# A change to a kernel

A Trainium2 kernel in Tile. Each change is traced through the code before it is run; then its result is given, and at the end why.

## The reference

~~~python
import numpy as np
def setup_inputs():
    N, E, D = 512, 65536, 1024
    return {
        "features": np.random.randn(N, D).astype(np.float32),
        "src": np.random.randint(0, N, size=(E,)).astype(np.int64),
        "dst": np.random.randint(0, N, size=(E,)).astype(np.int64),
        "w": np.random.randn(D, D).astype(np.float32),
    }
def reference(features, src, dst, w):
    N, D = features.shape
    src_feat = features[src]
    msg = src_feat @ w
    out = np.zeros((N, D), dtype=np.float32)
    np.add.at(out, dst, msg)
    return out.astype(np.float32)
import numpy as _np_drawn
_drawn = setup_inputs
def setup_inputs():
    _np_drawn.random.seed(125018694)
    return _drawn()
~~~

## The kernel

This version passes the check below.

~~~python
from contextlib import ExitStack
import concourse.bass as bass
import concourse.tile as tile
from concourse import bass_utils, mybir
from concourse._compat import with_exitstack
from concourse.masks import make_identity
F32 = mybir.dt.float32
F16 = mybir.dt.float16
BF16 = mybir.dt.bfloat16
F8 = mybir.dt.float8e5
I32 = mybir.dt.int32
I16 = mybir.dt.int16
Alu = mybir.AluOpType
Act = mybir.ActivationFunctionType
DR = mybir.MatmulPerfMode.DoubleRow
P = 128
N = 512
D = 1024
E = 65536
NT = E // P
NS = N // P
ND = D // P
LANES = 4
KR = 32
BK = 4
BT = LANES * BK
NB = NT // BT
NG = NT // LANES
WD, WS = 64, 32
NW = WS + WD
FAR = -(2.0 ** 32)
UNIT = 2.0 ** 14
CHUNKS = (32, 64, 96, 160, 160)
def count_in_full(ctx, tc, sb, ring, psum, raw, f_sb, w_sb, ident, out):
    nc = tc.nc
    ft_sb = sb.tile([P, ND, NS, P], F16, name="ft_sb")
    h_sb = sb.tile([P, NS, D], F16, name="h_sb")
    for i in range(NS):
        ps = psum.tile([P, ND, P], F16, name="ft_ps", tag="bank")
        for m in range(ND):
            nc.tensor.transpose(ps[:, m, :], f_sb[:, i, m * P : (m + 1) * P], ident[:])
        nc.vector.tensor_copy(ft_sb[:, :, i, :], ps[:])
        for h in range(2):
            ps = psum.tile([P, 512], F32, name="h_ps", tag="bank")
            for m in range(ND):
                nc.tensor.matmul(
                    ps[:], ft_sb[:, m, i, :], w_sb[:, m, h * 512 : (h + 1) * 512], start=(m == 0), stop=(m == ND - 1)
                )
            nc.vector.tensor_copy(h_sb[:, i, h * 512 : (h + 1) * 512], ps[:])
    W = 4
    wide = sb.tile([P, N], I16, name="wide")
    nc.gpsimd.iota(wide[:], pattern=[[1, N]], base=0, channel_multiplier=0)
    zero = sb.tile([P, N], BF16, name="zero")
    nc.vector.memset(zero[:], 0.0)
    full = [psum.tile([P, N], F32, name=f"full{i}", tag="bank") for i in range(NS)]
    for i in range(NS):
        nc.tensor.matmul(full[i][:], zero[:, 0:P], zero[:], start=True, stop=False, skip_group_check=True)
    key = sb.tile([P, 2, W], I16, name="key")
    hot = sb.tile([P, 2, W, N], BF16, name="hot")
    with tc.For_i(0, NT, W) as t:
        nc.vector.tensor_copy(key[:, 0, :], raw[:, 1, bass.ds(t, W), 0])
        nc.vector.tensor_copy(key[:, 1, :], raw[:, 0, bass.ds(t, W), 0])
        for a in range(2):
            nc.vector.tensor_tensor(
                hot[:, a],
                wide[:].unsqueeze(1).broadcast_to([P, W, N]),
                key[:, a].unsqueeze(2).broadcast_to([P, W, N]),
                op=Alu.is_equal,
            )
        for u in range(W):
            for i in range(NS):
                nc.tensor.matmul(
                    full[i][:], hot[:, 0, u, 256 * (i // 2) + i % 2 : 256 * (i // 2) + 256 : 2], hot[:, 1, u, :],
                    start=False, stop=False, skip_group_check=True,
                )
    whole = sb.tile([P, N], I32, name="whole")
    part = sb.tile([P, N], I32, name="part")
    c16 = sb.tile([P, 2, NS, N], F16, name="c16")
    for i in range(NS):
        nc.tensor.matmul(full[i][:], zero[:, 0:P], zero[:], start=False, stop=True, skip_group_check=True)
        nc.vector.tensor_copy(whole[:], full[i][:])
        nc.vector.tensor_scalar(part[:], whole[:], 255, None, op0=Alu.bitwise_and)
        nc.vector.tensor_copy(c16[:, 0, i, :], part[:])
        nc.vector.tensor_scalar(part[:], whole[:], 8, None, op0=Alu.logical_shift_right)
        nc.vector.tensor_copy(c16[:, 1, i, :], part[:])
    for b in range(NS):
        o_sb = ring.tile([P, D], F32, name="o_full", tag="o_sb")
        for h in range(2):
            ps = [psum.tile([P, 512], F32, name=f"part_ps{a}", tag="bank") for a in range(2)]
            for a in range(2):
                for i in range(NS):
                    nc.tensor.matmul(
                        ps[a][:], c16[:, a, i, b * P : (b + 1) * P], h_sb[:, i, h * 512 : (h + 1) * 512],
                        start=(i == 0), stop=(i == NS - 1),
                    )
            o = o_sb[:, h * 512 : (h + 1) * 512]
            nc.vector.tensor_copy(o, ps[0][:])
            nc.vector.scalar_tensor_tensor(o, ps[1][:], 256.0, o, op0=Alu.mult, op1=Alu.add)
        nc.sync.dma_start(out[b * P : (b + 1) * P, :], o_sb[:])
@with_exitstack
def kernel_body(
    ctx: ExitStack,
    tc: tile.TileContext,
    features: bass.AP,
    src: bass.AP,
    dst: bass.AP,
    w: bass.AP,
    out: bass.AP,
):
    nc = tc.nc
    sb = ctx.enter_context(tc.tile_pool(name="sb", bufs=1))
    ring = ctx.enter_context(tc.tile_pool(name="ring", bufs=4))
    acc = ctx.enter_context(tc.tile_pool(name="acc", bufs=1, space=bass.MemoryType.PSUM))
    psum = ctx.enter_context(tc.tile_pool(name="psum", bufs=7, space=bass.MemoryType.PSUM))
    def bank(name, dtype=F32, cols=512):
        return psum.tile([P, cols], dtype, name=name, tag="bank")
    order = ExitStack()
    order.enter_context(tc.manual_schedule())
    v = nc.vector
    raw = sb.tile([P, 2, NT, 4], I16, name="raw")
    src_v = src.rearrange("(p j) -> p j", p=P)
    dst_v = dst.rearrange("(p j) -> p j", p=P)
    for lo, hi in ((0, 32), (32, 128), (128, NT)):
        nc.sync.dma_start(raw[:, 0, lo:hi], dst_v[:, lo:hi].bitcast(I16))
        nc.sync.dma_start(raw[:, 1, lo:hi], src_v[:, lo:hi].bitcast(I16))
    f_sb = sb.tile([P, NS, D], F16, name="f_sb")
    w_sb = sb.tile([P, ND, D], F16, name="w_sb")
    def load_f(a):
        nc.gpsimd.dma_start(
            f_sb[:, 2 * a : 2 * a + 2, :],
            features[256 * a : 256 * a + 256, :].rearrange("(p b) d -> p b d", b=2),
        )
    def load_w(h):
        nc.gpsimd.dma_start(
            w_sb[:, 4 * h : 4 * h + 4, :],
            w[512 * h : 512 * h + 512, :].rearrange("(m p) d -> p m d", p=P),
        )
    lane_row = sb.tile([P, 1], I16, name="lane_row")
    nc.gpsimd.iota(lane_row[:], pattern=[[0, 1]], base=0, channel_multiplier=1)
    ident = sb.tile([P, P], F16, name="ident")
    make_identity(nc, ident[:])
    ones = sb.tile([P, 1], F32, name="ones")
    nc.gpsimd.memset(ones[:], 1.0)
    blank = sb.tile([P, 512], BF16, name="blank")
    v.memset(blank[:], 0.0)
    junk = bank("junk")
    def warm(n):
        for _ in range(n):
            nc.tensor.matmul(junk[:], blank[:, 0:P], blank[:], start=True, stop=True)
    wkey = sb.tile([P, 3, 3], I16, name="wkey")
    codes = sb.tile([P, 3, KR], BF16, name="codes")
    code_t = sb.tile([P, 3, KR], BF16, name="code_t")
    v.memset(codes[:], 0.0)
    for j in range(2):
        v.tensor_scalar(
            wkey[:, :, j], lane_row[:].broadcast_to([P, 3]), 2 * j, 3,
            op0=Alu.logical_shift_right, op1=Alu.bitwise_and,
        )
    v.tensor_scalar(wkey[:, 0, 2:3], lane_row[:], 4, 1, op0=Alu.logical_shift_right, op1=Alu.bitwise_and)
    v.tensor_scalar(wkey[:, 1, 2:3], wkey[:, 0, 2:3], 2.0, None, op0=Alu.add)
    v.tensor_copy(wkey[:, 2, 2:3], wkey[:, 0, 2:3])
    def code(o, keys, k):
        v.tensor_scalar(o, keys, float(k), FAR, op0=Alu.not_equal, op1=Alu.mult)
    for k in range(4):
        code(codes[:, 0:2, k : k + 17 : 8], wkey[:, 0:2, :], k)
        code(codes[:, 2, 4 + k : 13 + k : 8], wkey[:, 2, 0:2], k)
        code(codes[:, 2, 20 + k : 21 + k], wkey[:, 2, 2:3], k % 2)
        v.memset(codes[:, 0:2, 24 + k : 25 + k], 60.0 * 256.0 ** k)
    v.memset(codes[:, 2, 28:29], 1.0)
    v.transpose(code_t[:].rearrange("p g w -> p (g w)"), codes[:].rearrange("p g r -> p (g r)"))
    warm(10)
    x16 = sb.tile([P, 2, NT], I16, name="x16")
    odd = sb.tile([P, 2, NT], I16, name="odd")
    top = sb.tile([P, NT], I16, name="top")
    byte = sb.tile([P, NT], BF16, name="byte")
    todo = []
    ready = [0]
    def do(n):
        for _ in range(min(n, len(todo))):
            op, z = todo.pop(0)
            op()
            ready[0] = z or ready[0]
    def then(op, z=None):
        todo.append((op, z))
    def bits(o, x, sh, m):
        then(lambda: v.tensor_scalar(o, x, sh, m, op0=Alu.logical_shift_right, op1=Alu.bitwise_and))
    def mac(o, a, s, b):
        then(lambda: v.scalar_tensor_tensor(o, a, s, b, op0=Alu.mult, op1=Alu.add))
    def lin(o, a, s, b):
        then(lambda: v.tensor_scalar(o, a, float(s), float(b), op0=Alu.mult, op1=Alu.add))
    dig = sb.tile([P, 4, 2, NT], I16, name="dig")
    rows = sb.tile([P, NG, P], BF16, name="rows")
    def prep(lo, n):
        c = slice(lo, lo + n)
        z = (lo + n) // BK
        feat = ring.tile([P, n // BK, KR, BK], BF16, name="feat", tag="feat", bufs=2, padded_shape=[P, max(CHUNKS) // BK, KR, BK])
        def by4(x):
            return x.rearrange("p (g t) -> p g t", t=BK)
        def hot4(k):
            then(lambda: v.tensor_scalar(
                feat[:, :, k : KR : 4, :].rearrange("p g j t -> p j g t"),
                dig[:, :, :, c].rearrange("p j a (g t) -> p (j a) g t", t=BK),
                float(k), None, op0=Alu.is_equal))
        then(lambda: v.tensor_copy(x16[:, :, c], raw[:, :, c, 0]))
        for j in range(3):
            bits(dig[:, j, :, c], x16[:, :, c], 3 + 2 * j, 3)
        bits(dig[:, 3, :, c], x16[:, :, c], 1, 3)
        bits(odd[:, :, c], x16[:, :, c], 0, 1)
        bits(top[:, c], x16[:, 1, c], 8, 1)
        hot4(0)
        mac(top[:, c], top[:, c], 2.0, odd[:, 1, c])
        hot4(1)
        mac(top[:, c], odd[:, 0, c], 4.0, top[:, c])
        hot4(2)
        lin(byte[:, c], top[:, c], 12, 4)
        hot4(3)
        mac(feat[:].bitcast(I16)[:, :, 28, :], by4(dig[:, 3, 1, c]), 1024.0, by4(byte[:].bitcast(I16)[:, c]))
        def turn(g0, g1):
            then(lambda: v.transpose(
                rows[:, g0:g1, :].rearrange("p g e -> p (g e)").bitcast(I32),
                feat[:, g0 - lo // BK : g1 - lo // BK].rearrange("p g r t -> p (g r t)").bitcast(I32)
                .rearrange("p (g r t) -> p g t r", r=KR, t=2),
            ), g1)
        for g0 in range(lo // BK, z, 8):
            turn(g0, min(g0 + 8, z))
    hot = [None] * NB
    def score(b):
        ps = [psum.tile([P, BK, NW], F32, name=f"score{l}", tag="bank", padded_shape=[P, BK, 128]) for l in range(LANES)]
        for k in range(BK):
            for l in range(LANES):
                r = slice(KR * l, KR * l + KR)
                nc.tensor.matmul(
                    ps[l][:, k, :], rows[r, b * BK + k, :], code_t[r].rearrange("r g w -> r (g w)"), start=True, stop=True
                )
        return ps
    def clip(b, ps):
        hot[b] = [ring.tile([P, BK, NW], I32, name=f"hot{l}", tag="hot", bufs=16) for l in range(LANES)]
        for l in range(LANES):
            if l % 2 == 0 or (b % 4 == 1 and l == 3) or b < 2:
                nc.scalar.activation(hot[b][l][:], ps[l][:], Act.Relu)
            else:
                v.tensor_scalar(hot[b][l][:], ps[l][:], 0.0, None, op0=Alu.max)
                do(2)
    cnt = acc.tile([P, 256], F32, name="cnt", tag="cnt", padded_shape=[P, 512])
    def count(b):
        for l in range(LANES):
            o8 = hot[b][l][:].rearrange("p k w -> p (k w)").bitcast(F8).rearrange("p (k c) -> p k c", k=BK)
            for k in range(0, BK, 2):
                nc.tensor.matmul(
                    cnt[:],
                    o8[:, k : k + 2, 4 * WD : 4 * NW],
                    o8[:, k : k + 2, 0 : 4 * WD],
                    start=(b == 0 and l == 0 and k == 0),
                    stop=(b == NB - 1 and l == LANES - 1 and k == BK - 2),
                    perf_mode=DR,
                )
    lo = 0
    for n in CHUNKS:
        prep(lo, n)
        lo += n
    def need(z):
        while ready[0] < z:
            do(1)
    AHEAD = 2
    for b in range(NB + AHEAD):
        if b < NB:
            need((b + 1) * BK)
            clip(b, score(b))
        if b >= AHEAD:
            count(b - AHEAD)
        if b == 14:
            go = sb.tile([1, 1], I16, name="go")
            nc.gpsimd.tensor_copy(go[:], x16[0:1, 0, NT - 1 : NT])
            load_f(0)
            load_f(1)
            load_w(0)
            load_w(1)
    v_i = sb.tile([P, 256], I32, name="v_i")
    v.tensor_scalar(v_i[:], cnt[:], UNIT, None, op0=Alu.mult)
    c_sb = sb.tile([P, NS, 2, 256], F16, name="c_sb")
    sums = sb.tile([P, 9], F32, name="sums")
    for i in range(NS):
        for j in range(2):
            k = 3 * i + 12 * j
            dig_i = sb.tile([P, 256], I32, name=f"dig{i}{j}")
            if k == 21:
                v.tensor_scalar(dig_i[:], v_i[:], k, None, op0=Alu.logical_shift_right)
            else:
                v.tensor_scalar(dig_i[:], v_i[:], k, 7, op0=Alu.logical_shift_right, op1=Alu.bitwise_and)
            nc.scalar.activation(
                c_sb[:, i, j, :], dig_i[:], Act.Copy, accum_out=sums[:, 2 * i + j : 2 * i + j + 1]
            )
    v.tensor_reduce(sums[:, 8:9], cnt[:], axis=mybir.AxisListType.X, op=Alu.max)
    v.tensor_scalar(sums[:, 8:9], sums[:, 8:9], 2.0**24 / UNIT, 2.0**20, op0=Alu.is_ge, op1=Alu.mult)
    rs = sb.tile([P, 1], F32, name="rs")
    v.tensor_reduce(rs[:], sums[:], axis=mybir.AxisListType.X, op=Alu.add)
    at_ps = [bank(f"at{m}") for m in range(ND - 1)]
    at_ps.append(acc.tile([P, 512], F32, name="at_last", tag="cnt"))
    for i in range(NS):
        for m in range(ND):
            nc.tensor.matmul(
                at_ps[m][:], f_sb[:, i, m * P : (m + 1) * P], c_sb[:, i].rearrange("p j c -> p (j c)"),
                start=(i == 0), stop=(i == NS - 1),
            )
    at_sb = sb.tile([P, ND, 2, 2, P], F16, name="at_sb")
    for m in range(ND):
        (v.tensor_copy if m % 2 else nc.scalar.copy)(at_sb[:, m].rearrange("p j b c -> p (j b c)"), at_ps[m][:])
    out_v = out.rearrange("(b p two) d -> two b p d", p=P, two=2)
    flag = sb.tile([1, 1], I32, name="flag")
    for n, (j, b) in enumerate(((0, 0), (0, 1), (1, 0), (1, 1))):
        o_sb = ring.tile([P, D], F32, name="o_sb", tag="o_sb")
        for h in range(2):
            c = slice(h * 512, h * 512 + 512)
            ps = bank("o_ps")
            for m in range(ND):
                nc.tensor.matmul(ps[:], at_sb[:, m, j, b, :], w_sb[:, m, c], start=(m == 0), stop=(m == ND - 1))
            (nc.scalar.copy if h == 0 else v.tensor_copy)(o_sb[:, c], ps[:])
            nc.sync.dma_start(out_v[j, b, :, c], o_sb[:, c])
        if n == 0:
            tot_ps = psum.tile([1, 1], F32, name="tot_ps", tag="bank", padded_shape=[P, 512])
            nc.tensor.matmul(tot_ps[:], rs[:], ones[:], start=True, stop=True)
            v.tensor_scalar(flag[:], tot_ps[:], float(E), None, op0=Alu.not_equal)
    order.close()
    over = nc.values_load(flag[0:1, 0:1], min_val=0, max_val=1)
    with tc.If(over > 0):
        count_in_full(ctx, tc, sb, ring, psum, raw, f_sb, w_sb, ident, out)
_INS = ['features', 'src', 'dst', 'w']
_OUTS = [((512, 1024), 'float32')]
def kernel(**inputs):
    import numpy as _np
    import concourse.bacc as _bacc
    import concourse.tile as _tile
    from concourse import mybir as _mybir
    from concourse.bass_utils import run_bass_kernel_spmd as _run
    nc = _bacc.Bacc("TRN2", target_bir_lowering=False, num_devices=1)
    arrays, args = {}, []
    for name in _INS:
        a = _np.ascontiguousarray(inputs[name])
        if a.dtype.kind in "iu":
            a = a.astype(_np.int64)
        arrays[f"in_{name}_dram"] = a
        args.append(nc.dram_tensor(f"in_{name}_dram", a.shape, _mybir.dt.from_np(a.dtype), kind="ExternalInput").ap())
    for i, (shape, dtype) in enumerate(_OUTS):
        dt = _mybir.dt.from_np(_np.dtype(dtype))
        args.append(nc.dram_tensor(f"out_{i}_dram", shape, dt, kind="ExternalOutput").ap())
    with _tile.TileContext(nc) as tc:
        kernel_body(tc, *args)
    r = _run(nc, [arrays], core_ids=[0])
    got = tuple(r.results[0][f"out_{i}_dram"] for i in range(len(_OUTS)))
    return got[0]
~~~

## The check

Each version is built for the chip and then run in the instruction-level simulator with its race detector on. The run must end, and the outputs must be finite and agree with the reference within bounds. A version can fail by a data race, a semaphore race, a deadlock, NaN or inf, wrong values, a read of memory that it has not written, or a refusal by the build. The simulator fills memory that was never written with NaN and refuses most reads of bytes that still belong to an earlier tile. Tile gives a tile its slot at its first write; tiles of one tag take their slots in the order in which the code first writes them, while other ready work may be reordered; a deadlock over slots is found when the kernel is built. The race detector takes semaphore waits and drains, with what follows from them, as order. Queue order serves between TensorE's matmuls and transposes, except in the row-tile case below; on another engine it does not order a compute instruction's write after an earlier compute instruction's read, whatever the distance. It also counts as data races, when nothing orders them, two engines on one PSUM bank and 32-partition quadrant, reads included; two matmuls from different row tiles of one tiling mode into one bank and quadrant; and two Pool instructions in which different Q7 cores both read or both write the same 16 partitions, the cores being counted from each operand's start partition. A wait on an engine's compute instruction covers its earlier compute instructions. Most reads of SBUF or PSUM bytes last written under another tensor's name are refused, padding included.

## Change 1, to the kernel above

~~~diff
--- before.py
+++ after.py
@@ -22,6 +22,7 @@
 ND = D // P
 LANES = 4
 KR = 32
+KU = 29
 BK = 4
 BT = LANES * BK
 NB = NT // BT
@@ -47,6 +48,17 @@
                     ps[:], ft_sb[:, m, i, :], w_sb[:, m, h * 512 : (h + 1) * 512], start=(m == 0), stop=(m == ND - 1)
                 )
             nc.vector.tensor_copy(h_sb[:, i, h * 512 : (h + 1) * 512], ps[:])
+    keys = sb.tile([P, 2, NT], I16, name="keys")
+    low = sb.tile([P, NT], I16, name="low")
+    nc.vector.tensor_copy(keys[:, 1, :], raw[:, 0, :, 0])
+    nc.vector.tensor_copy(low[:], raw[:, 1, :, 0])
+    nc.vector.tensor_scalar(keys[:, 0, :], low[:], 384, None, op0=Alu.bitwise_and)
+    nc.vector.tensor_scalar(low[:], low[:], 127, None, op0=Alu.bitwise_and)
+    half = sb.tile([P, 2, NT], I16, name="half")
+    nc.vector.tensor_scalar(half[:, 0, :], low[:], 1, None, op0=Alu.logical_shift_right)
+    nc.vector.tensor_scalar(half[:, 1, :], low[:], 1, 6, op0=Alu.bitwise_and, op1=Alu.logical_shift_left)
+    for a in range(2):
+        nc.vector.tensor_tensor(keys[:, 0, :], keys[:, 0, :], half[:, a, :], op=Alu.add)
     W = 4
     wide = sb.tile([P, N], I16, name="wide")
     nc.gpsimd.iota(wide[:], pattern=[[1, N]], base=0, channel_multiplier=0)
@@ -58,8 +70,8 @@
     key = sb.tile([P, 2, W], I16, name="key")
     hot = sb.tile([P, 2, W, N], BF16, name="hot")
     with tc.For_i(0, NT, W) as t:
-        nc.vector.tensor_copy(key[:, 0, :], raw[:, 1, bass.ds(t, W), 0])
-        nc.vector.tensor_copy(key[:, 1, :], raw[:, 0, bass.ds(t, W), 0])
+        nc.vector.tensor_copy(key[:, 0, :], keys[:, 0, bass.ds(t, W)])
+        nc.vector.tensor_copy(key[:, 1, :], keys[:, 1, bass.ds(t, W)])
         for a in range(2):
             nc.vector.tensor_tensor(
                 hot[:, a],
@@ -70,7 +82,7 @@
         for u in range(W):
             for i in range(NS):
                 nc.tensor.matmul(
-                    full[i][:], hot[:, 0, u, 256 * (i // 2) + i % 2 : 256 * (i // 2) + 256 : 2], hot[:, 1, u, :],
+                    full[i][:], hot[:, 0, u, i * P : (i + 1) * P], hot[:, 1, u, :],
                     start=False, stop=False, skip_group_check=True,
                 )
     whole = sb.tile([P, N], I32, name="whole")
@@ -127,8 +139,7 @@
     w_sb = sb.tile([P, ND, D], F16, name="w_sb")
     def load_f(a):
         nc.gpsimd.dma_start(
-            f_sb[:, 2 * a : 2 * a + 2, :],
-            features[256 * a : 256 * a + 256, :].rearrange("(p b) d -> p b d", b=2),
+            f_sb[64 * a : 64 * a + 64], features.rearrange("(i q a) d -> a q i d", i=NS, a=2)[a]
         )
     def load_w(h):
         nc.gpsimd.dma_start(
@@ -141,6 +152,9 @@
     make_identity(nc, ident[:])
     ones = sb.tile([P, 1], F32, name="ones")
     nc.gpsimd.memset(ones[:], 1.0)
+    feats = [sb.tile([P, max(CHUNKS) // BK, KR, BK], BF16, name=f"feat{a}") for a in range(2)]
+    for a in range(2):
+        nc.gpsimd.memset(feats[a][:, :, KU:KR, :], 0.0)
     blank = sb.tile([P, 512], BF16, name="blank")
     v.memset(blank[:], 0.0)
     junk = bank("junk")
@@ -170,57 +184,63 @@
     v.transpose(code_t[:].rearrange("p g w -> p (g w)"), codes[:].rearrange("p g r -> p (g r)"))
     warm(10)
     x16 = sb.tile([P, 2, NT], I16, name="x16")
-    odd = sb.tile([P, 2, NT], I16, name="odd")
-    top = sb.tile([P, NT], I16, name="top")
+    odd = sb.tile([P, NT], I16, name="odd")
+    field = sb.tile([P, NT], I16, name="field")
     byte = sb.tile([P, NT], BF16, name="byte")
     todo = []
     ready = [0]
-    def do(n):
-        for _ in range(min(n, len(todo))):
-            op, z = todo.pop(0)
-            op()
-            ready[0] = z or ready[0]
-    def then(op, z=None):
-        todo.append((op, z))
-    def bits(o, x, sh, m):
-        then(lambda: v.tensor_scalar(o, x, sh, m, op0=Alu.logical_shift_right, op1=Alu.bitwise_and))
-    def mac(o, a, s, b):
-        then(lambda: v.scalar_tensor_tensor(o, a, s, b, op0=Alu.mult, op1=Alu.add))
-    def lin(o, a, s, b):
-        then(lambda: v.tensor_scalar(o, a, float(s), float(b), op0=Alu.mult, op1=Alu.add))
+    credit = [0.0]
+    def do():
+        op, ns, z = todo.pop(0)
+        op()
+        credit[0] -= ns
+        ready[0] = z or ready[0]
+    def spend(ns):
+        credit[0] += ns
+        while todo and credit[0] >= todo[0][1]:
+            do()
+    def need(z):
+        while ready[0] < z:
+            do()
+    def then(op, n, rate, z=None):
+        todo.append((op, 70 + n * rate, z))
+    def bits(o, x, sh, m, n):
+        then(lambda: v.tensor_scalar(o, x, sh, m, op0=Alu.logical_shift_right, op1=Alu.bitwise_and), n, 0.26)
+    def mac(o, a, s, b, n):
+        then(lambda: v.scalar_tensor_tensor(o, a, s, b, op0=Alu.mult, op1=Alu.add), n, 1.04)
     dig = sb.tile([P, 4, 2, NT], I16, name="dig")
     rows = sb.tile([P, NG, P], BF16, name="rows")
-    def prep(lo, n):
+    def prep(a, lo, n):
         c = slice(lo, lo + n)
         z = (lo + n) // BK
-        feat = ring.tile([P, n // BK, KR, BK], BF16, name="feat", tag="feat", bufs=2, padded_shape=[P, max(CHUNKS) // BK, KR, BK])
+        feat = feats[a % 2][:, 0 : n // BK]
         def by4(x):
             return x.rearrange("p (g t) -> p g t", t=BK)
         def hot4(k):
             then(lambda: v.tensor_scalar(
-                feat[:, :, k : KR : 4, :].rearrange("p g j t -> p j g t"),
-                dig[:, :, :, c].rearrange("p j a (g t) -> p (j a) g t", t=BK),
-                float(k), None, op0=Alu.is_equal))
-        then(lambda: v.tensor_copy(x16[:, :, c], raw[:, :, c, 0]))
-        for j in range(3):
-            bits(dig[:, j, :, c], x16[:, :, c], 3 + 2 * j, 3)
-        bits(dig[:, 3, :, c], x16[:, :, c], 1, 3)
-        bits(odd[:, :, c], x16[:, :, c], 0, 1)
-        bits(top[:, c], x16[:, 1, c], 8, 1)
-        hot4(0)
-        mac(top[:, c], top[:, c], 2.0, odd[:, 1, c])
-        hot4(1)
-        mac(top[:, c], odd[:, 0, c], 4.0, top[:, c])
-        hot4(2)
-        lin(byte[:, c], top[:, c], 12, 4)
-        hot4(3)
-        mac(feat[:].bitcast(I16)[:, :, 28, :], by4(dig[:, 3, 1, c]), 1024.0, by4(byte[:].bitcast(I16)[:, c]))
+                feat[:, :, k : k + 25 : 4, :].rearrange("p g j t -> p j g t"),
+                dig[:].rearrange("p j a c -> p (j a) c")[:, 0:7, c].rearrange("p j (g t) -> p j g t", t=BK),
+                float(k), None, op0=Alu.is_equal), 7 * n, 0.26)
+        then(lambda: v.tensor_copy(x16[:, :, c], raw[:, :, c, 0]), 2 * n, 1.04)
+        x, xd, xs = x16[:, :, c], x16[:, 0, c], x16[:, 1, c]
+        bits(field[:, c], xs, 7, 3, n)
+        bits(odd[:, c], xd, 0, 1, n)
+        bits(dig[:, 0, :, c], x, 3, 3, 2 * n)
+        mac(field[:, c], odd[:, c], 4.0, field[:, c], n)
+        bits(dig[:, 1, :, c], x, 5, 3, 2 * n)
+        then(lambda: v.tensor_scalar(byte[:, c], field[:, c], 12.0, 4.0, op0=Alu.mult, op1=Alu.add), n, 0.26)
+        bits(dig[:, 2, 0, c], xd, 7, 3, n)
+        bits(dig[:, 2, 1, c], xs, 0, 1, n)
+        bits(dig[:, 3, :, c], x, 1, 3, 2 * n)
+        for k in range(4):
+            hot4(k)
+        mac(feat.bitcast(I16)[:, :, 28, :], by4(dig[:, 3, 1, c]), 1024.0, by4(byte[:].bitcast(I16)[:, c]), n)
         def turn(g0, g1):
             then(lambda: v.transpose(
                 rows[:, g0:g1, :].rearrange("p g e -> p (g e)").bitcast(I32),
                 feat[:, g0 - lo // BK : g1 - lo // BK].rearrange("p g r t -> p (g r t)").bitcast(I32)
                 .rearrange("p (g r t) -> p g t r", r=KR, t=2),
-            ), g1)
+            ), 16 * 4 * (g1 - g0), 1.04, g1)
         for g0 in range(lo // BK, z, 8):
             turn(g0, min(g0 + 8, z))
     hot = [None] * NB
@@ -228,7 +248,7 @@
         ps = [psum.tile([P, BK, NW], F32, name=f"score{l}", tag="bank", padded_shape=[P, BK, 128]) for l in range(LANES)]
         for k in range(BK):
             for l in range(LANES):
-                r = slice(KR * l, KR * l + KR)
+                r = slice(KR * l, KR * l + KU)
                 nc.tensor.matmul(
                     ps[l][:, k, :], rows[r, b * BK + k, :], code_t[r].rearrange("r g w -> r (g w)"), start=True, stop=True
                 )
@@ -236,11 +256,11 @@
     def clip(b, ps):
         hot[b] = [ring.tile([P, BK, NW], I32, name=f"hot{l}", tag="hot", bufs=16) for l in range(LANES)]
         for l in range(LANES):
-            if l % 2 == 0 or (b % 4 == 1 and l == 3) or b < 2:
+            if l in (() if b < 2 else (1, )):
+                v.tensor_scalar(hot[b][l][:], ps[l][:], 0.0, None, op0=Alu.max)
+            else:
                 nc.scalar.activation(hot[b][l][:], ps[l][:], Act.Relu)
-            else:
-                v.tensor_scalar(hot[b][l][:], ps[l][:], 0.0, None, op0=Alu.max)
-                do(2)
+        spend(800)
     cnt = acc.tile([P, 256], F32, name="cnt", tag="cnt", padded_shape=[P, 512])
     def count(b):
         for l in range(LANES):
@@ -254,13 +274,8 @@
                     stop=(b == NB - 1 and l == LANES - 1 and k == BK - 2),
                     perf_mode=DR,
                 )
-    lo = 0
-    for n in CHUNKS:
-        prep(lo, n)
-        lo += n
-    def need(z):
-        while ready[0] < z:
-            do(1)
+    for a, n in enumerate(CHUNKS):
+        prep(a, sum(CHUNKS[:a]), n)
     AHEAD = 2
     for b in range(NB + AHEAD):
         if b < NB:
~~~

### Trace

1. Hunks in order.
- `KU = 29` is new.
- Fallback: new `keys`, `low`, `half`; the loop reads `keys`; the `full[i]` lhsT becomes the columns `i*P:(i+1)*P`.
- `load_f` fills 64 partitions per DMA in a new row order.
- `feats[0..1]` in `sb` replace ring tag `feat`; GpSimd zeroes rows 29:32.
- `odd` becomes [P, NT], `field` replaces `top`; `do/spend/need/then` pace by credit.
- `prep`: new digit definitions, `hot4` writes 7 rows per k, row 28 comes from `mac` alone.
- `score` contracts 29 partitions; `clip` puts only lane 1 (b ≥ 2) on VectorE.
- The `prep` loop passes the chunk index `a`.

2. `load_f`. With `"(i q a) d -> a q i d"`, i=4, a=2, q=64, row = 128i + 2q + a. The view `[a]` is [64, 4, 1024] and matches `f_sb[64a:64a+64]`. So `f_sb[p, i]` holds node 128i + 2(p%64) + p//64. Both halves are written at b == 14, and the fp32 to F16 cast stays on GpSimd, the queue that casts.

3. Layout of `feat`. Row `k + 4*(2j + a)` is the one-hot of `dig[:, j, a]`, a=0 dst, a=1 src. `k : k+25 : 4` gives k, k+4, …, k+24, seven rows, against `[:, 0:7, c]`. Over k = 0..3 this covers rows 0..27. Rows 24..27 are dst bits 1-2, row 28 is the `mac`, rows 29..31 the memset. Every row that `turn` reads is written under the name `feat{a}`. All of `dig[:, 0..3]` is written for chunk c before `hot4`: j=2 in two halves, `xd` and `xs`. The bf16 memset has runs of 12 elements at offset 116, element-aligned SBUF.

4. Does the code table still fit the src digits? For partition p, with w = p%32, group 2 has `codes[:, 2, 4+k]` and `12+k` keyed on w bits 0-1 and 2-3. These meet src digit 0 (bits 3-4) and digit 1 (bits 5-6). Row `20+k` is keyed on w bit 4 against `k % 2`.
- Before: src digit 2 = bits 7-8, `k % 2` picked bit 7, and the field was bit8*2 + bit0 + 4*dst_odd.
- Now: `bits(dig[:, 2, 1, c], xs, 0, 1, n)` gives bit 0, in {0, 1}. Only rows 20 and 21 are ever hot, and they compare w bit 4 with src bit 0.
So w = bits3-4 + 4*bits5-6 + 16*bit0.

5. The byte inside the word. Row 28 = `dig[:,3,1]*1024 + bits(byte)`, with src bits 1-2 added at bit 10 of the bf16 pattern, which is exponent +8 per step, a factor 256 per step. `byte` = 12*field + 4. With the step s = bits1-2, the score is (12f+4)*256^s, and the I32 write places it in byte s. The `count` lhsT column is then 4w + s = bits1-2 + 4*bits3-4 + 16*bits5-6 + 64*bit0. For src = 128i + 2q + a, q = bits 1..6 and a = bit 0, so the `cnt` partition is 64a + q, exactly the `f_sb` partition of step 2. Test src = 131 = 128 + 3: i=1, q=1, a=1, partition 65; `f_sb[65, 1]` = 128 + 2 + 1 = 131.

6. The field. `field` = src bits 7-8 = i, then `+ 4*odd` of dst, f = i + 4j, range 0..7 as before. Byte 12f+4 as fp8e5 has exponent field 3f+1, value 2^(3f-14); times `UNIT` = 2^14 gives 2^(3f). The extraction uses `k = 3*i + 12*j` = 3f. The largest bf16 input, 88, is exact, and 3072 + 0x42B0 = 20144 fits I16. In `mac(field, odd, 4.0, field)` the output equals `in1` at identical addresses, and both inputs start at partition 0. The dst digits are bits 3-4, 5-6, 7-8, 1-2, the same as before, since the old shift 7 with mask 3 is kept for `xd`.

7. `score` with 29 partitions. `r` = 0:29, 32:61, 64:93, 96:125. Starts stay at 0/32/64/96, which the Trainium skill, "TensorE: Matmul & The Clock Gate", gives as the tile positions. `rows[r]` and `code_t[r]` agree at K=29. Dropped rows 29..31 of `codes` are zero from `v.memset(codes[:], 0.0)`, so nothing is lost. Is an odd count of 29 refused? The Trainium skill does not say; "PSUM — Partial Sum Buffer" reports a tile rounded up for odd output partition counts, which concerns M, not K. This stays a residual build risk. Each lane writes its own tile `score{l}`, so the row tiles of one batch never share a bank.

8. Can a chunk overwrite `feats[a % 2]` before its last reader is traced? `todo` is popped from the front only. Chunk 0 (buffer 0) queues its `turn(0, 8)` before any op of chunk 1; chunk 2 reuses buffer 0 after that. Chunk 3 (buffer 1, 160 columns, 40 groups, g 48..88) follows chunk 1's turns (8..24); chunk 4 (buffer 0, g 88..128) follows chunk 2's (24..48). The write-after-read on VectorE is on one Tile tile, for which Tile tracks the dependency and emits the semaphores. The index `g0 - lo // BK` runs 0..40, inside the 40 groups.

9. Pacing. `need((b+1)*BK)` forces `do()` until `ready[0]` ≥ 4b+4; b=0 needs 4 and gets 8, b=31 needs 128, the last `turn`, so `todo` empties. Can `go` read unwritten `x16[0:1, 0, 511]` at b == 14? b=12 needs 52 > 48, b=14 needs 60, so chunk 3 is traced up to `turn(56, 64)`. Column 511 belongs to chunk 4's first op, so credit decides it.

10. Credit by hand; op cost = 70 + n*rate. Per chunk, 16 ops before turns: 16*70 = 1120, plus n*(2.08 + 2*1.04 + 0.26*(5 + 6 + 28)) = 14.3n. A turn of 8 groups costs 70 + 532.5 = 602.5.
- Chunk 0: 1120 + 458 + 602 = 2180.
- Chunk 1: 1120 + 915 + 1205 = 3240.
- Chunk 2: 1120 + 1373 + 1807 = 4300.
- Chunk 3: 1120 + 2288 + 3012 = 6420.
Sum 16140, and chunk 4's copy adds 70 + 333 = 403, total 16543. `do()` subtracts from `credit` also under `need`, so credit = 800 per batch minus all ops done. After `clip(14)`, 15 spends give 12000. `spend` runs an op only while the cumulative cost stays ≤ 12000. Forced work at b=14: 9720 + 3408 + 1205 = 14333 > 12000. Credit is −2333 and `spend` does nothing.

11. So at b == 14 `nc.gpsimd.tensor_copy(go[:], x16[0:1, 0, NT-1:NT])` is traced before `v.tensor_copy(x16[:, :, c], raw[:, :, c, 0])` for c = 352:512. In the passing code, `do(2)` ran up to four or more ops a batch on top of `need`, reaching chunk 4 earlier: 64 ops by b=6 forced to 21+22+21, then about 4 per batch plus forcing at b=12 left it near that point. Here the count above is exact for the printed numbers: the read precedes its writer in program order. Tile orders the later write after the read, so the two bytes at column 511 of `x16` are unwritten when GpSimd reads them. No other line writes that column.

12. Fallback. `keys[:,0]` = (src & 384) + ((src & 127) >> 1) + 64*(src & 1) = 128i + 64a + q, matching step 2. It runs only if a digit overflows; mean count is 0.25 per cell, so eight in one cell is unlikely.

13. Weighing. The re-indexing is consistent, and the K=29 matmul is only a possible refusal. The read of `x16[0:1, 0, 511]` before its write is certain on every schedule. Its value is I16 and `go` feeds nothing, so it cannot surface as NaN; it passes only if the simulator tolerates such a read. The check lists a read of unwritten memory as a failure, so that is the expected outcome.

Verdict before the run: it reads memory that it has not written, or goes out of bounds (chance of passing: 17 in 100).

### Result

The version read memory that it had not written, or went out of bounds.

~~~text
RuntimeError: Attempt to read data for sbuf tensor x16_131 (id: 18) accessed memory that's uninitialized
~~~

## Trying a fix

Step 11 found it: the tensor `x16_131` is `x16`, and the read is `go`'s, of column 511 at `b == 14`. 131 and 18 are likely bookkeeping numbers. The repair reads column 351 instead, whose copy step 9 already shows traced; credit pacing stays.

~~~diff
--- before.py
+++ after.py
@@ -286,5 +286,5 @@
         if b == 14:
             go = sb.tile([1, 1], I16, name="go")
-            nc.gpsimd.tensor_copy(go[:], x16[0:1, 0, NT - 1 : NT])
+            nc.gpsimd.tensor_copy(go[:], x16[0:1, 0, NT - CHUNKS[-1] - 1 : NT - CHUNKS[-1]])
             load_f(0)
             load_f(1)
~~~

`need(60)` forces chunk 3's copy of columns 192:352 before `go`, whatever the credit. That copy reads `raw` from the same 128:512 loads, so the loads of features and weights still follow them. No tile or byte of space is added. The new row order, the 29-row contraction and the fallback's keys agree by hand; what remains is a fault that the early stop hid. Chance of passing: 90 in 100.

The patched version passed the check.

The run confirms the cure: `go` now reads column 351, written before it, and the outputs agree, though the patched version was not run on a chip. Given up is the wait for the last chunk's copy; the wait for the `raw` loads stays. The fixed index leans on `CHUNKS` and on `need(60)`. Keeping column 511 and moving the block to `b == 22`, where `need(92)` traces its writer, is another place, untested.

## Why change 1 failed

A read of unwritten SBUF such as `go`'s is refused, by the check's rule, and Tile can only make a read wait for a writer that the code has already traced. In the passing kernel, `do(2)` in `clip` protected the line: 75 entries had been popped after `clip` at b = 12, the writer being entry 72. No instruction reads `go`, so on a chip the stale value would reach no output.

The trace in hindsight. Steps 9 to 11 decided it, by the right cause.

Step 10, "16 ops before turns", is false: there are 15, so 1050. The chunks cost 2110, 3170, 4230 and 6350; the sum is 15861 and the total 16264, first affordable at b = 20. Forced work at b = 14 is 14053 and credit is −2053. The conclusion stands.

Step 11, "64 ops by b=6 forced to 21+22+21", is false. The old chunks 0 to 2 hold 16, 17 and 18 entries; 49 are popped after `need` at b=6 and 53 after `clip`. "forcing at b=12" is false too: `ready[0]` was already 88, and `do(2)` popped the writer there. "Four or more ops a batch" overstates it: `do(2)` popped at most four. "The count above is exact" is false as well, since step 10 counted one op too many per chunk; the order it gives is still right.

The patched version settles step 7's doubt, as the 29-partition matmul builds and runs, and bears out the re-indexing for these inputs. The changed fallback is likely not run.

To carry over. When a change alters the pacing, order or length of a deferred list of operations, recount which entries have been traced at each line outside the list that reads their output.
